# One transformer layer: attention, gated recurrence and a product-key expert layer

A Trainium2 kernel in Tile, and a series of changes to it. Each change is traced through the code, then its result is given.

The layer computes modulated norms, windowed attention, a gated recurrence and an expert layer over 128 blocks of 128 experts, splitting fp32 operands into high and low parts for the matmuls. During key selection, `ahead` loads, splits and multiplies expert blocks below `NSP` and stores their activations in `d_ge`, while `staged` writes the selection weights to `d_G`. The final loop runs `stages(j)` over `order`: it loads a block four places ahead, splits it, weighs it, and accumulates it in six PSUM banks. Beside this, `step()` drives a chain of gathers on the Pool queue with dot products and sums on DVE. Tiles rotate through fixed slots per tag (`raw` 4, `whi` and `wlo` 3, `vr` 3, `yb` 6, `gat` 6), and a slot is free again when the last access of its tile is done.

## The inputs

The reference program's inputs, by name, type and shape:

~~~text
x_prompt: float32 [1, 512, 1024]
x_sample: float32 [8, 1, 1024]
cache_kv_w128: float32 [1, 8, 128, 2, 8, 64]
cache_kv_w512: float32 [1, 8, 512, 2, 8, 64]
cache_kv_w2048: float32 [1, 8, 1024, 2, 8, 64]
state_hgrn: float32 [1, 8, 8, 128, 128]
c_prompt: float32 [1, 1024]
c_sample: float32 [8, 1024]
w_ada: float32 [1, 1024, 6144]
b_ada: float32 [1, 6144]
norm1_w: float32 [1, 1024]
norm2_w: float32 [1, 1024]
w_in: float32 [1, 1024, 10752]
q_norm_w: float32 [1, 64]
k_norm_w: float32 [1, 64]
hg_lb_logits: float32 [2, 1024]
hg_norm_w: float32 [1, 128]
w_br_a: float32 [1, 512, 1024]
w_br_b: float32 [1, 1024, 1024]
w_o: float32 [1, 1024, 1024]
w_peer_q: float32 [1, 1024, 2048]
peer_subkeys: float32 [1, 2, 128, 128]
peer_u: float32 [1, 16384, 1024]
peer_v: float32 [1, 16384, 1024]
~~~

## The kernel

This version passes the check below. Parts that the changes do not touch are left out, as marked.

~~~python
from contextlib import ExitStack
from functools import partial
import numpy as np
import concourse.bass as bass
import concourse.tile as tile
from concourse import mybir
from concourse.masks import make_identity
from concourse._compat import with_exitstack
F32 = mybir.dt.float32
F32R = mybir.dt.float32r
BF16 = mybir.dt.bfloat16
I32 = mybir.dt.int32
U32 = mybir.dt.uint32
U8 = mybir.dt.uint8
AF = mybir.ActivationFunctionType
ALU = mybir.AluOpType
AX = mybir.AxisListType
PSUM = bass.MemoryType.PSUM
DRAM = bass.MemoryType.DRAM
P = 128
D = 1024
KC = D // P
NT = 512
NS = 8
N = NT + NS
NH = N // 2
EPS = 1e-6
NEG = -1.0e30
LEVELS = (64, 32, 16, 8, 4, 2, 1)
NSP = 52
UAHEAD = 2
MO = (2,) * 8 + (0,) * 8
MH = (0,) * 8
NB = 3 * P
NCAND = 4 * 16 + 12 * 4
GI = 4
SPANS = ((0, 0, 64, 256), (0, 32, 96, 320), (64, 64, 128, 416), (64, 96, 128, 480))
RAW = 4
LAG = 4
PLAIN = (0, 1)
GT = ((0,),(1,),(2,),(3,),(),(4,),(5,),(6,))
GL = (7,)
HD = (1, 3, 5, 7)
QKV = 12
QB = 1
NB_ = dict(sq=1, rs=2, shi=2, slo=2)
GU = (0, 1, 2, 4, 5, 6, 8, 9, 10, 12, 13, 14)
# ... lines 48 to 72 left out
def layer(ctx, tc, A, O, K):
    nc = tc.nc
    act, dve, pool, pe, dma, dma2 = nc.scalar, nc.vector, nc.gpsimd, nc.tensor, nc.sync, nc.sync
    cp = ctx.enter_context(tc.tile_pool(name="cp", bufs=1))
    dr = ctx.enter_context(tc.tile_pool(name="dr", bufs=1, space=DRAM))
    ident = cp.tile([P, P], F32, name="ident")
    make_identity(nc, ident)
    eps = cp.tile([P, 1], F32, name="eps")
    pool.memset(eps, EPS)
    ones_d = cp.tile([P, P], F32, name="ones_d")
    pool.memset(ones_d, 1.0 / D)
    iota = cp.tile([P, P], F32, name="iota")
    cols = cp.tile([P, 84], F32, name="cols")
    modsT = cp.tile([P, 48, 10], F32, name="modsT")
    cT = cp.tile([P, KC, 10], F32, name="cT")
    c20 = cp.tile([P, KC, 20], F32R, name="c20")
    a1 = cp.tile([P, KC, 9], F32, name="a1")
    a2 = cp.tile([P, KC, 9], F32, name="a2")
    lb = cp.tile([P, 8], F32, name="lb")
    oml = cp.tile([P, 8], F32, name="oml")
    wq8 = cp.tile([P, 1], F32, name="wq8")
    d_x = dr.tile([4, P, D], F32, name="d_x")
    d_xs = dr.tile([NS, D], F32, name="d_xs")
    d_g2 = dr.tile([10, D], F32, name="d_g2")
    d_s = dr.tile([KC, 2, P, N], F32, name="d_s")
    d_q = dr.tile([NS, 3, 512], F32, name="d_q")
    d_kv = dr.tile([NS, 3, 2, 512], F32, name="d_kv")
    d_hv = dr.tile([8, NS, P], F32, name="d_hv")
    d_h2 = dr.tile([NS, D], F32, name="d_h2")
    d_si = dr.tile([NS, 8, 16], I32, name="d_si")
    d_sg = dr.tile([NS, 8, 16], F32, name="d_sg")
    d_ge = dr.tile([NSP, P, NB], F32, name="d_ge")
    d_G = dr.tile([NB // 32, P, P * 32], F32, name="d_G")
    def col(i):
        return cols[:, i:i + 1]
    C_B, C_N1, C_N2, C_L0, C_L1, C_Q, C_K, C_HG = 0, 48, 56, 64, 72, 80, 81, 82
    def split(hi, lo, src, eng=None, first=None):
        if first:
            first.tensor_copy(hi, src)
        else:
            act.activation(hi, src, AF.Copy)
        return (eng or dve).tensor_tensor(out=lo, in0=src, in1=hi.bitcast(F32), op=ALU.subtract)
    psums = ExitStack()
    pP = psums.enter_context(tc.tile_pool(name="pP", bufs=2, space=PSUM))
    banks = [psums.enter_context(tc.tile_pool(name="pA", bufs=4, space=PSUM))]
    wp = ctx.enter_context(tc.tile_pool(name="wp", bufs=3, side="right"))
    yb = ctx.enter_context(tc.tile_pool(name="yb", bufs=1, side="right"))
    mix = ExitStack()
    xp = mix.enter_context(tc.tile_pool(name="xp", bufs=1, side="right"))
    hs_ = ExitStack()
    fp = hs_.enter_context(tc.tile_pool(name="fp", bufs=1))
    def bank(name="pa"):
        return banks[-1].tile([P, 512], F32, tag="pa", name=name)
    def pair_bank():
        return pP.tile([P, 2, 512], F32, tag="pp", name="pp")
    def half(ps):
        return ps[:, :, :NH]
    def two(t):
        return t.rearrange("p (s n) -> p s n", s=2)
    def yblk(name):
        return yb.tile([P, N], F32, tag="yb", name=name, bufs=6)
    def wtile(tag, dt, bufs=3, pl=None):
        return (pl or wp).tile([P, KC * P], dt, tag=tag, name=tag, bufs=bufs)
    def wload(src, kc, width, eng=None, first=None, pl=None, bufs=(RAW, 3)):
        raw = wtile("raw", F32, bufs[0], pl)
        r = raw[:, :kc * width].rearrange("p (k c) -> p k c", k=kc)
        dma.dma_start(r, src)
        hi, lo = wtile("whi", F32R, bufs[1], pl), wtile("wlo", F32R, bufs[1], pl)
        n = kc * width
        split(hi[:, :n], lo[:, :n], raw[:, :n], eng, first)
        return [x[:, :n].rearrange("p (k c) -> p k c", k=kc) for x in (hi, lo)]
    def proj(src, kc, xhi, xlo, eng=None, w=None):
        whi, wlo = w or wload(src, kc, P, eng)
        ps = pair_bank()
        for k in range(kc):
            first, last = k == 0, k == kc - 1
            for w, x, n in ((whi, xhi, 0), (whi, xlo, 1), (wlo, xhi, 2)):
                for s in range(2):
                    pe.matmul(ps[:, s, :NH], w[:, k, :], x[:, k, s * NH:(s + 1) * NH],
                              start=first and n == 0, stop=last and n == 2)
        return ps
    def mods(slabs, pl=None, between=None):
        def columns(s, pb):
            n = 10 if pl and 1 in PLAIN else 20
            ps, pt = pb[:, :256], pb[:, 256:]
            mrow = yblk("mrow")[:n, :256]
            act.activation(mrow, ps[0:n, :256], AF.Copy)
            for i in range(2):
                pe.transpose(out=pt[:, i * n:i * n + n], in_=mrow[:, i * P:(i + 1) * P], identity=ident[:n, :n])
# ... lines 162 to 168 left out
        for s in slabs:
            pb = bank("pm") if pl else pair_bank()[:, 0]
            for k2 in (1, 0):
                src = A["w_ada"][s, k2]
                if pl and k2 in PLAIN:
                    raw = wtile("raw", F32, 6, pl).rearrange("p (k c) -> p k c", k=4)
                    dma.dma_start(raw, src)
                    for k in range(4):
                        pe.matmul(pb[0:10, :256], cT[:, k2 * 4 + k, :], raw[:, k, :], start=k2 == 1 and k == 0,
                                  stop=k2 == 0 and k == 3)
                    continue
                whi, wlo = wload(src, 4, 256, pool if k2 and not pl else None, None, pl, (6 if pl else RAW, 3))
                for k in range(4):
                    kk = k2 * 4 + k
                    pe.matmul(pb[0:20, :256], c20[:, kk, :], whi[:, k, :], start=k2 == 1 and k == 0, stop=False)
                    pe.matmul(pb[0:10, :256], c20[:, kk, 0:10], wlo[:, k, :], start=False, stop=k2 == 0 and k == 3)
            if between and last:
                between()
                between = None
# ... lines 188 to 191 left out
    def gain(a, sc0, w0, c0=0, n=KC):
        dve.scalar_tensor_tensor(out=a[:, c0:c0 + n], in0=modsT[:, sc0 + c0:sc0 + c0 + n, 0:9], scalar=1.0,
                                 in1=cols[:, w0 + c0:w0 + c0 + n, None].to_broadcast([P, n, 9]),
                                 op0=ALU.add, op1=ALU.mult)
    def modulate_samples(hs, a, sh0, hi, lo):
        dve.tensor_mul(hs, hs, a[:, :, 1:9])
        dve.tensor_add(hs, hs, modsT[:, sh0:sh0 + 8, 1:9])
        split(hi[:, :, NT:], lo[:, :, NT:], hs)
    def modulate_chunk(c, t, x, rs, a, sh0, hi, lo, eng):
        dve.scalar_tensor_tensor(out=t, in0=x, scalar=a[:, c, 0:1], in1=rs[:, :NT], op0=ALU.mult, op1=ALU.mult)
        dve.tensor_scalar(t, t, modsT[:, sh0 + c, 0:1], None, op0=ALU.add)
        split(hi[:, c, :NT], lo[:, c, :NT], t, eng)
    hT_hi = fp.tile([P, KC, N], F32R, name="hT_hi")
    hT_lo = fp.tile([P, KC, N], F32R, name="hT_lo")
    with tc.tile_pool(name="st", bufs=1) as st:
        dma.dma_start(cT, A["cT"])
        sg = st.tile([P, KC, 10], F32, name="sg")
        act.activation(sg, cT, AF.Sigmoid)
        dve.tensor_mul(cT, cT, sg)
        act.activation(c20[:, :, 0:10], cT, AF.Copy)
        dve.tensor_tensor(out=c20[:, :, 10:20], in0=cT, in1=c20[:, :, 0:10].bitcast(F32), op=ALU.subtract)
        xT = st.tile([P, KC, N], F32, name="xT")
        hs = st.tile([P, KC, NS], F32, name="hs")
        rs = st.tile([P, N], F32, name="rs")
        def small():
            dma.dma_start(cols[:, :83], A["cols"])
            nc.scalar.dma_start(iota, K["iota"])
            dve.tensor_scalar(wq8, col(C_Q), 0.125, None, op0=ALU.mult)
        def norms():
# ... lines 221 to 223 left out
            for c in range(KC):
                sq = st.tile([P, N], F32, tag="sq", name="sq", bufs=2)
# ... lines 226 to 231 left out
            dve.tensor_tensor(out=hs, in0=xT[:, :, NT:], in1=rs[:, None, NT:].to_broadcast([P, KC, NS]), op=ALU.mult)
        for s in mods((0, 4, 1, 5, 2, 6, 3, 7), st, small):
            if s == 0:
                norms()
            if s >= 4:
                gain(a1, 8, C_N1, 2 * s - 8, 2)
                for c in (2 * s - 8, 2 * s - 7):
                    modulate_chunk(c, xT[:, c, :NT], xT[:, c, :NT], rs, a1, 0, hT_hi, hT_lo, pool if c % 2 else dve)
        modulate_samples(hs, a1, 0, hT_hi, hT_lo)
    att = xp.tile([P, 4, N], F32, name="att")
    ph_ = ExitStack()
    hb = ph_.enter_context(tc.tile_pool(name="hb", bufs=1))
    def hblk(name):
        return hb.tile([P, N], F32, tag="hb", name=name, bufs=12)
    def wcol(c0):
        return A["w_in"][c0 // P]
# ... lines 248 to 254 left out
        def finish():
            for s in range(2):
                ps = bank("pn")
                for i, t in enumerate(parts):
                    pe.matmul(ps[:, :NH], lhsT, t[:, s * NH:(s + 1) * NH], start=i == 0, stop=i == len(parts) - 1)
                act.activation(rs[:, s * NH:(s + 1) * NH], ps[:, :NH], AF.Sqrt, bias=eps)
            dve.reciprocal(rs, rs)
            dve.scalar_tensor_tensor(out=x, in0=x, scalar=w, in1=rs, op0=ALU.mult, op1=ALU.mult)
        return finish
    def r4(t):
        return t[:, :NT].rearrange("p (j r) -> p r j", r=4)
    mx = hb.tile([P, 8], F32, name="mx", bufs=1)
    e0 = hb.tile([P, 8], F32, name="e0", bufs=1)
    e1 = hb.tile([P, 8], F32, name="e1", bufs=1)
# ... lines 269 to 277 left out
    with tc.tile_pool(name="at", bufs=2) as at:
        m0 = at.tile([P, 4, NT], BF16, name="m0", bufs=1)
        m12 = at.tile([P, 256], F32, name="m12", bufs=1)
        bd_ = at.tile([P, P], F32, name="bd_", bufs=1)
        bd = at.tile([P, P], F32R, name="bd", bufs=1)
        pool.dma_start(m0, K["m0"].rearrange("p (r s) -> p r s", r=4))
        dma2.dma_start(m12, K["m12"])
        dma2.dma_start(bd_, K["bd"])
        act.activation(bd, bd_, AF.Copy)
        kvo = (O["kv0"], O["kv1"], O["kv2"])
        slabs = mods(range(8, 24))
        for hp in range(4):
            q, k, v, vtm = {}, {}, {}, {}
            for g in range(3):
                for t, dst, w in ((0, q, wq8), (1, k, col(C_K)), (2, v, None)):
                    ps = proj(wcol(t * 1536 + g * 512 + hp * P), KC, hT_hi, hT_lo)
                    x = at.tile([P, N], F32, tag="qkv", name="x", bufs=QKV)
                    act.activation(two(x), half(ps), AF.Copy)
                    if t:
                        finish()
                    if w is not None:
                        finish = norm_bc(x, bd, w, lambda n, dt: at.tile([P, N], dt, tag=n, name=n, bufs=NB_[n]))
                    dst[g] = x
                vt = at.tile([P, 4, P], F32, tag=f"vt{g}", name="vt", bufs=1)
                pv = bank("pv")
                for r in range(4):
                    pe.transpose(out=pv[:, r * P:(r + 1) * P],
                                 in_=v[g][:, r * P:(r + 1) * P] if g == 0 else r4(v[g])[:, r], identity=ident)
                act.activation(vt.rearrange("p r c -> p (r c)"), pv, AF.Copy)
                vtm[g] = vt
                for i, src in ((0, k[g]), (1, v[g])):
# ... lines 309 to 312 left out
                qt = at.tile([NS, 3, P], F32, tag="qt", name="qt", bufs=2)
# ... lines 314 to 316 left out
            qs_, ks_ = ([at.tile([P, NT], F32R, tag=f"{n}{hh}", name=n, bufs=QB) for hh in range(2)] for n in ("qs", "ks"))
            k_lo = at.tile([P, NT], F32R, tag="k_lo", name="k_lo", bufs=QB)
            for hh in range(2):
                b, o = (slice(64 * i, 64 * i + 64) for i in (hh, 1 - hh))
                for t, x in ((qs_[hh], q[0]), (ks_[hh], k[0])):
                    act.activation(t[b], x[b, :NT], AF.Copy)
                pool.tensor_tensor(out=qs_[hh][o], in0=q[0][b, :NT], in1=qs_[hh][b].bitcast(F32), op=ALU.subtract)
                dve.tensor_copy(ks_[hh][o], ks_[hh][b].bitcast(F32))
                pool.tensor_tensor(out=k_lo[b], in0=k[0][b, :NT], in1=ks_[hh][b].bitcast(F32), op=ALU.subtract)
            for r in range(4):
                po = bank("po")
                for hh in range(2):
# ... lines 329 to 335 left out
                    sm = at.tile([P, 768], F32, tag="sm", name="sm")
                    st4 = at.tile([P, 4], F32, tag="st4", name="st4", bufs=4)
# ... lines 338 to 343 left out
                    rl = at.tile([P, 1], F32, tag="rl", name="rl", bufs=4)
                    dve.reciprocal(rl, st4[:, 3:4])
                    dve.tensor_scalar(sm, sm, rl, None, op0=ALU.mult)
                    pt = at.tile([P, 544], F32, tag="pt", name="pt")
# ... lines 348 to 362 left out
    def decode_attention(da, hp_):
        caches = (A["cache_kv_w128"], A["cache_kv_w512"], A["cache_kv_w2048"])
        dil, nrow = (1, 4, 16), (128, 128, 67)
        def taps(b, i, g, name):
            t = da.tile([P, 512], F32, tag="tap", name=name, bufs=4)
            n = 128 if g < 2 else 64
            src = caches[g][0, b, :, i].rearrange("(t d) h e -> t d (h e)", d=dil[g])[:, 0]
            dma2.dma_start(t[:n], src)
            if g == 2:
                dma2.dma_start(t[64:67], d_kv[b, :, i])
            return t
        sc = da.tile([P, 3, 64], F32, name="sc", bufs=1)
        for b in range(NS):
            for g in range(3):
                kt = taps(b, 0, g, "kt")
                n = nrow[g]
                qb = da.tile([P, 512], F32, tag="qb", name="qb", bufs=2)
# ... lines 380 to 383 left out
                pr = da.tile([P, 512], F32, tag="pr", name="pr", bufs=1)
# ... lines 385 to 391 left out
        pr = da.tile([64, 323], F32, name="pr2", bufs=1)
        s4 = da.tile([64, 4], F32, name="s4", bufs=1)
# ... lines 394 to 402 left out
        pw = da.tile([P, 3, 64], F32, name="pw", bufs=1)
# ... lines 404 to 406 left out
        one_v = da.tile([P, 1], F32, name="one_v", bufs=1)
# ... lines 408 to 419 left out
    hg = mix.enter_context(tc.tile_pool(name="hgo", bufs=1, side="right")).tile([P, KC, N], F32, name="hg")
    with tc.tile_pool(name="da", bufs=2) as da, tc.tile_pool(name="hgp", bufs=2) as hp_:
        lv = hp_.tile([P, 9 * 64], U8, name="lv", bufs=1)
        reset = hp_.tile([P, NT], BF16, name="reset", bufs=1)
        ones_v = hp_.tile([P, P], F32, name="ones_v", bufs=1)
        pool.memset(ones_v, 1.0 / P)
        pool.dma_start(reset, K["reset"])
        def t2(name, bufs=None):
            return hp_.tile([P, N], F32, tag="t2", name=name, bufs=14)[:, :NT]
        w = hp_.tile([P, 9 * 64], F32, name="w", bufs=1)
        dma2.dma_start(w, K["lv"])
        dve.tensor_copy(lv, w)
        def t128(t):
            return t[:, :NT].rearrange("p (a c) -> p a c", c=P)
        def gates(c):
            for i in range(2):
                ps = proj(wcol(8704 + i * D + c * P), KC, hT_hi, hT_lo)
                y = yblk("y")
                act.activation(two(y), half(ps), AF.Sigmoid)
                dma2.dma_start(d_s[c, i], y)
        for h in range(8):
            if h == 4:
                decode_attention(da, hp_)
            def hcol(i):
                return wcol(4608 + i * D + h * P)
# ... lines 445 to 481 left out
            vs = hp_.tile([NS, P], F32, tag="vs", name="vs")
# ... lines 483 to 525 left out
            for a in range(4):
# ... lines 527 to 532 left out
                new = hp_.tile([P, P], F32, tag="state", name="state", bufs=2)
# ... lines 534 to 540 left out
            ss = hp_.tile([P, NS, P], F32, tag="ss", name="ss", bufs=1)
            dma2.dma_start(ss, A["state_hgrn"][h])
            vb = hp_.tile([P, NS, P], F32, tag="vb", name="vb", bufs=1)
# ... lines 544 to 551 left out
            ob = hp_.tile([P, N], F32, tag="t2", name="ob", bufs=14)
            act.activation(ob[:, :NT], po, AF.Copy)
            dve.tensor_copy(ob[:, NT:], pos[:, :NS])
            norm_bc(ob, ones_v, col(C_HG), lambda n, dt: hp_.tile([P, N], dt, tag="t2", name=n, bufs=14))()
# ... lines 556 to 564 left out
    xp2 = hs_.enter_context(tc.tile_pool(name="xp2", bufs=1))
    yp = mix.enter_context(tc.tile_pool(name="yp", bufs=1, side="right"))
    a_hi = xp2.tile([P, 4, N], F32R, name="a_hi")
    a_lo = xp2.tile([P, 4, N], F32R, name="a_lo")
    g_hi = xp2.tile([P, KC, N], F32R, name="g_hi")
    g_lo = xp2.tile([P, KC, N], F32R, name="g_lo")
    y_hi = yp.tile([P, KC, N], F32R, name="y_hi")
    y_lo = yp.tile([P, KC, N], F32R, name="y_lo")
# ... lines 573 to 589 left out
    lp2 = ctx.enter_context(tc.tile_pool(name="lp2", bufs=1))
    h_hi = lp2.tile([P, KC, N], F32R, name="h_hi")
    h_lo = lp2.tile([P, KC, N], F32R, name="h_lo")
    h3 = lp2.tile([P, D], F32, name="h3")
    accs = lp2.tile([NS, D], F32, name="accs")
    sel3 = lp2.tile([P, 3, 8, 16], F32, name="sel3")
    idx3 = lp2.tile([P, P], I32, name="idx3")
    one = lp2.tile([P, 1], F32, name="one")
    pool.memset(one, 1.0)
    idx_s = lp2.tile([P, 8], I32, name="idx_s")
    g_s = lp2.tile([P, 8], F32, name="g_s")
    d_s8 = lp2.tile([P, 8], F32, name="d_s8")
    by16 = lp2.tile([P, NS], F32, name="by16")
    dve.tensor_reduce(out=by16, in_=ident.rearrange("p (b j) -> p b j", j=16), op=ALU.add, axis=AX.X)
    d3 = lp2.tile([P, P], F32, name="d3")
    tks = ExitStack()
    tk = tks.enter_context(tc.tile_pool(name="tk", bufs=1))
    lps = ExitStack()
    lp = lps.enter_context(tc.tile_pool(name="lp", bufs=1))
    xT = lp.tile([P, KC, N], F32, name="x1T")
    skT = tk.tile([P, 2, P], F32, name="skT")
    dma2.dma_start(skT, A["skT"])
    pr = [bank("pr") for _ in range(2)]
    def squares(c):
        sq = yblk("sq")
        act.activation(sq, xT[:, c], AF.Square)
        for s in range(2):
            pe.matmul(pr[s][:, :NH], ones_d, sq[:, s * NH:(s + 1) * NH], start=c == 0, stop=c == KC - 1)
    for c in range(KC):
# ... lines 619 to 624 left out
        xc = lp.tile([P, N], F32, tag="xc", name="xc", bufs=3)
# ... lines 626 to 635 left out
    sp = ctx.enter_context(tc.tile_pool(name="sp", bufs=1, side="right"))
    acc3 = sp.tile([P, D], F32, name="acc3")
# ... lines 638 to 644 left out
    def wq_load(i):
        raws[i] = wtile("raw", F32, RAW)
        dma.dma_start(raws[i].rearrange("p (k c) -> p k c", k=KC), A["w_peer_q"][i])
    def wq_split(i):
        hi, lo = wtile("whi", F32R), wtile("wlo", F32R)
        split(hi, lo, raws.pop(i), pool)
        wq.append([x.rearrange("p (k c) -> p k c", k=KC) for x in (hi, lo)])
    wq_load(2)
    wq_load(3)
    def rows_out(dst, src, n):
        pt = pair_bank()
        for c in range(KC):
            pe.transpose(out=pt[:n, c // 4, c % 4 * P:(c % 4 + 1) * P], in_=src(c), identity=ident)
        t = lp.tile([P, D], F32, tag="xrow", name="xrow", bufs=2)
        act.activation(t[:n].rearrange("p (s n) -> p s n", s=2), pt[:n], AF.Copy)
        dma2.dma_start(dst, t[:n])
    for t in range(2):
        rows_out(d_x[t], lambda c: xT[:, c, t * P:(t + 1) * P], P)
    hs = lp.tile([P, KC, NS], F32, name="hs")
    ht = lp.tile([P, KC, P], F32, name="ht")
    dve.tensor_tensor(out=hs, in0=xT[:, :, NT:], in1=rs[:, None, NT:].to_broadcast([P, KC, NS]), op=ALU.mult)
    dve.tensor_mul(hs, hs, a2[:, :, 1:9])
    dve.tensor_add(hs, hs, modsT[:, 24:32, 1:9])
    act.activation(h_hi[:, :, NT:], hs, AF.Copy)
    def second(c, t):
        sh = modsT[:, 24 + c, 0:1]
        dve.scalar_tensor_tensor(out=h_lo[:, c, :NT], in0=t, scalar=sh, in1=h_hi[:, c, :NT].bitcast(F32), op0=ALU.add, op1=ALU.subtract)
        dve.tensor_scalar(ht[:, c], t[:, NB:NT], sh, None, op0=ALU.add)
    prev = None
    for c in range(KC):
# ... lines 675 to 677 left out
        if prev:
            second(*prev)
        else:
            dve.tensor_tensor(out=h_lo[:, :, NT:], in0=hs, in1=h_hi[:, :, NT:].bitcast(F32), op=ALU.subtract)
        prev = c, t
        if c in (1, 3):
            rows_out(d_x[2 + c // 2], lambda c_: xT[:, c_, (2 + c // 2) * P:(3 + c // 2) * P], P)
        elif c == 5:
            rows_out(d_xs, lambda c_: xT[:, c_, NT:], NS)
        elif c == 6:
            rows_out(d_g2, lambda c_: modsT[:, 40 + c_, :], 10)
    second(*prev)
    def tile3():
        p3 = pair_bank()
        for c in range(KC):
            pe.transpose(out=p3[:, c // 4, c % 4 * P:(c % 4 + 1) * P], in_=ht[:, c], identity=ident)
        act.activation(h3.rearrange("p (s n) -> p s n", s=2), p3, AF.Copy)
        rows_out(d_h2, lambda c: hs[:, c], NS)
    q0 = proj(None, KC, h_hi, h_lo, None, wq.pop(0))
    tile3()
    lps.close()
    tk1s = ExitStack()
    tk1 = tk1s.enter_context(tc.tile_pool(name="tk1", bufs=1))
    us, ut, ges = {}, {}, {}
    def load_u(i):
        t = wtile("raw", F32, RAW)
        dma.dma_start(t, A["uT"][i].rearrange("p k c -> p (k c)"))
        us[i] = t
    def split_u(i, eng):
        ur, u_hi, u_lo = us.pop(i), wtile("whi", F32R), wtile("wlo", F32R)
        split(u_hi, u_lo, ur, eng)
        ut[i] = [x.rearrange("p (k c) -> p k c", k=KC) for x in (u_hi, u_lo)]
    def dense(i):
        u_hi, u_lo = ut.pop(i)
        ph = bank("ph")
        for k in range(KC):
            for n, (w, x) in enumerate(((u_hi, h_hi), (u_hi, h_lo), (u_lo, h_hi))):
                pe.matmul(ph[:, :NB], w[:, k], x[:, k, :NB], start=k == 0 and n == 0, stop=k == KC - 1 and n == 2)
        ges[i] = ge = yblk("ge")[:, :NB]
        def gelu():
            act.activation(ge, ph[:, :NB], AF.Gelu_apprx_tanh)
            if i < NSP:
                nc.scalar.dma_start(d_ge[i], ge)
        return gelu
    done = [0, 0, 0]
    gelus = []
    def ahead(eng, wait=False):
        for k, f, n in ((2, load_u, 3), (1, lambda i: split_u(i, eng), 2)):
            while done[k] < min(NSP, done[0] + n):
                f(done[k])
                done[k] += 1
        if done[0] < NSP:
            gelus.append(dense(done[0]))
            done[0] += 1
            if not wait:
                gelus.pop(0)()
    def best16(n, x, vals, idx, size, tag, pools=None):
        y = (pools or tk1).tile([P, size], F32, tag=tag, name="y", bufs=2)
        dve.max(out=vals[:, 0:8], in_=x)
        dve.max_index(out=idx[:, 0:8], in_max=vals[:, 0:8], in_values=x)
        dve.match_replace(out=y[:n], in_to_replace=vals[:, 0:8], in_values=x, imm_value=-3.0e38)
        dve.max(out=vals[:, 8:16], in_=y[:n])
        dve.max_index(out=idx[:, 8:16], in_max=vals[:, 8:16], in_values=y[:n])
    def candidates(out, v1, v2, n, T):
        for a0, na, nb, o in ((0, 4, 16, 0), (4, 12, 4, 64)):
            dve.tensor_tensor(out=out[:, :, o:o + na * nb].rearrange("p t (a b) -> p t a b", b=nb),
                              in0=v1[:, :, a0:a0 + na, None].to_broadcast([n, T, na, nb]),
                              in1=v2[:, :, None, :nb].to_broadcast([n, T, na, nb]), op=ALU.add)
    def resolve(n, H, pos_, ix_, out, pools, bufs):
        pp = pools.tile([P, 2, H, 16], U32, tag=f"pp{H}", name="pp", bufs=bufs)
        pf = pools.tile([P, 3, H, 16], F32, tag=f"pf{H}", name="pf", bufs=bufs)
        far = pools.tile([P, H, 16], U8, tag=f"far{H}", name="far", bufs=bufs)
        dve.tensor_scalar(far[:n], pos_, 64, None, op0=ALU.is_ge)
        for p, (near, away) in enumerate(((4, 2), (15, 3))):
            op = ALU.bitwise_and if p else ALU.logical_shift_right
            e3 = pools.tile([P, H, 16, 16], BF16, tag=f"e3{H}", name="e3", bufs=bufs)
            dve.tensor_scalar(pp[:n, 0], pos_, near, None, op0=op)
            dve.tensor_scalar(pp[:n, 1], pos_, away, None, op0=op)
            dve.tensor_copy(pf[:n, p], pp[:n, 0])
            dve.tensor_scalar(pf[:n, 2], pp[:n, 1], 0.0 if p else -12.0, None, op0=ALU.add)
            dve.copy_predicated(pf[:n, p], far[:n], pf[:n, 2])
            pb = pools.tile([P, H, 16], BF16, tag=f"pb{H}", name="pb", bufs=bufs)
# ... lines 760 to 767 left out
    def weights(n, H, w, pools):
        sm = pools.tile([P, 2, H], F32, tag=f"sm{H}", name="sm")
        dve.tensor_reduce(out=sm[:n, 0], in_=w, op=ALU.add, axis=AX.X)
        dve.reciprocal(sm[:n, 1], sm[:n, 0])
        dve.tensor_tensor(out=w, in0=w, in1=sm[:n, 1, :, None].to_broadcast([n, H, 16]), op=ALU.mult)
    ssel = tk1.tile([64, 3, 1, 16], F32, name="ssel")
    qs = tk1.tile([P, 2, NS, 8], F32, name="qs")
    val = tk1.tile([P, 4, 8, 2, 16], F32, name="val")
    ix = tk1.tile([P, 4, 8, 2, 16], U32, name="ix")
    sval = tk1.tile([64, 2, 16], F32, name="sval")
    six = tk1.tile([64, 2, 16], U32, name="six")
    tk2s = ExitStack()
    tk2 = tk2s.enter_context(tc.tile_pool(name="tk2", bufs=1))
    def scores(i, q):
        h, p = divmod(i, 2)
        pt = bank("pt")
        for t in range(4):
            pe.matmul(pt[:, t * P:(t + 1) * P], q[:, t * P:(t + 1) * P], skT[:, p], start=True, stop=True)
        sc = tk2.tile([P, NT], F32, tag="sc", name="sc", bufs=4)
        act.activation(sc, pt, AF.Copy)
        return h, p, sc
    def best_keys(h, p, sc):
        for t in (3, 0, 1, 2):
            best16(P, sc[:, t * P:(t + 1) * P], val[:, t, h, p], ix[:, t, h, p], P, "y1", tk2)
    before = None
    for i in range(16):
        if i + 4 < 16:
            wq_load(i + 4)
        elif i > 12:
            load_u(i - 13)
            done[2] += 1
        ps = proj(None, KC, h_hi, h_lo, None, wq.pop(0)) if i else q0
        if i < 14:
            wq_split(i + 2)
        else:
            split_u(i - 14, pool)
            done[1] += 1
        q = yblk("q")
        act.activation(two(q), half(ps), AF.Copy)
        pool.tensor_copy(qs[:, i % 2, :, i // 2], q[:, NT:])
        if before:
            best_keys(*scores(*before))
        before = i, q
    ahead(pool)
    best_keys(*scores(*before))
    pt = bank("pt")
    for p in range(2):
        pe.matmul(pt[:64, p * P:(p + 1) * P], qs[:, p].rearrange("e b h -> e (b h)"), skT[:, p], start=True, stop=True)
    sc = tk2.tile([P, NT], F32, tag="sc", name="sc", bufs=4)
    act.activation(sc[:64, :256], pt[:64, :256], AF.Copy)
    ahead(pool)
    for p in range(2):
        best16(64, sc[:64, p * P:(p + 1) * P], sval[:, p], six[:, p], P, "y1", tk2)
    tk2s.close()
    def choose(n, H, v1, v2, ix_, top, pos, out):
        cand = tk1.tile([P, H, NCAND], F32, tag=f"cand{H}", name="cand", bufs=1)[:n]
# ... lines 824 to 834 left out
    def choose_tile(t, sel):
        top = tk1.tile([P, 8, 16], F32, tag="top", name="top", bufs=1)
        pos = tk1.tile([P, 8, 16], U32, tag="pos", name="pos", bufs=1)
        yield from choose(P, 8, val[:, t, :, 0], val[:, t, :, 1], lambda p: ix[:, t, :, p], top, pos, lambda i: sel[:, i])
    steps = [0, 0]
    def gather(tab, idx):
        t = sp.tile([P, D], F32, tag="gat", name="gat", bufs=6)
        pool.indirect_dma_start(out=t, out_offset=None, in_=A[tab][0], in_offset=bass.IndirectOffsetOnAxis(ap=idx, axis=0))
        return t
    def chosen_samples():
        stop_ = tk1.tile([64, 1, 16], F32, name="stop_")
        spos = tk1.tile([64, 1, 16], U32, name="spos")
        yield from choose(64, 1, sval[:, None, 0], sval[:, None, 1], lambda p: six[:, None, p], stop_, spos, lambda i: ssel[:, i])
        sidx = tk1.tile([64, 16], I32, name="sidx")
        dve.scalar_tensor_tensor(out=sidx, in0=ssel[:, 1, 0], scalar=128.0, in1=ssel[:, 2, 0], op0=ALU.mult, op1=ALU.add)
        dma.dma_start(d_si.rearrange("b h k -> (b h) k"), sidx)
        dma.dma_start(d_sg.rearrange("b h k -> (b h) k"), ssel[:, 0, 0])
        dma.dma_start(idx_s, d_si.rearrange("b h (i k) -> (b h i) k", i=2))
        dma.dma_start(g_s, d_sg.rearrange("b h (i k) -> (b h i) k", i=2))
    pend = []
    def later(f, lag=LAG):
        pend.append(f)
        while len(pend) > lag:
            pend.pop(0)()
    def chosen(n, nb, idx, h, dots, g, acc):
        junk = sp.tile([P, D], BF16, tag="junk", name="junk", bufs=1)
        def dot(s, ug):
            dve.scalar_tensor_tensor(out=junk, in0=ug, scalar=1.0, in1=h, op0=ALU.mult, op1=ALU.mult,
                                     accum_out=dots[:, s:s + 1])
            if s % nb == nb - 1:
                sl = slice(s + 1 - nb, s + 1)
                act.activation(dots[:, sl], dots[:, sl], AF.Gelu_apprx_tanh)
                dve.tensor_mul(dots[:, sl], dots[:, sl], g[:, sl])
        def add(s, vg):
            if s == 0:
                dve.tensor_scalar(acc, vg, dots[:, 0:1], None, op0=ALU.mult)
            else:
                dve.scalar_tensor_tensor(out=acc, in0=vg, scalar=dots[:, s:s + 1], in1=acc, op0=ALU.mult, op1=ALU.add)
        for su in range(n + nb + LAG):
            sv = su - nb - LAG
# ... lines 875 to 879 left out
    def chain():
        yield from chosen(P, 16, idx3, h3, d3, sel3[:, 0].rearrange("p h k -> p (h k)"), acc3)
        hb = sp.tile([P, D], F32, tag="gat", name="hb", bufs=6)
        for b in range(NS):
            nc.scalar.dma_start(hb[16 * b:16 * b + 16], d_h2[b:b + 1].to_broadcast([16, D]))
        acc_s = sp.tile([P, D], F32, tag="gat", name="acc_s", bufs=6)
        yield from chosen(8, 8, idx_s, hb, d_s8, g_s, acc_s)
        def total():
            for d in range(2):
                ps = bank("psum")
                pe.matmul(ps[:NS], by16, acc_s[:, d * 512:(d + 1) * 512], start=True, stop=True)
                act.activation(accs[:, d * 512:(d + 1) * 512], ps[:NS], AF.Copy)
        later(total)
        later(lambda: None, 0)
    sparse = chain()
    n_sparse = P + 16 + LAG + 16 + LAG
    def step():
        steps[1] += 1
        return next(sparse, 0) is None
    for k, _ in enumerate(choose_tile(3, sel3)):
        if k % 3 == 0:
            ahead(pool)
    dve.scalar_tensor_tensor(out=idx3, in0=sel3[:, 1].rearrange("p h k -> p (h k)"), scalar=128.0,
                             in1=sel3[:, 2].rearrange("p h k -> p (h k)"), op0=ALU.mult, op1=ALU.add)
    gp_ = ExitStack()
    gp = gp_.enter_context(tc.tile_pool(name="gp", bufs=1))
    oas, obs, pgs, sels, stages_ = {}, {}, {}, {}, {}
    def new_sel():
        return tk1.tile([P, 3, 8, 16], F32, tag="sel", name="sel", bufs=1)
    def turn(t, sel):
        pt = bank("pt")
        for i in range(3):
            pe.transpose(out=pt[:, i * P:(i + 1) * P], in_=sel[:, i].rearrange("p h k -> p (h k)"), identity=ident)
        sels[t] = tk1.tile([P, 3, P], F32, tag="selT", name="selT", bufs=2)
        act.activation(sels[t].rearrange("p i n -> p (i n)"), pt[:, :384], AF.Copy)
    def one_hots(g):
        t, n = g // 32, g % 32 * 4
        oas[g], obs[g] = (gp.tile([P, 4, P], F32, tag=x, name=x, bufs=3) for x in ("oa", "ob"))
        for o, i in ((oas[g], 2), (obs[g], 1)):
            dve.tensor_tensor(out=o, in0=iota[:, None, :].to_broadcast([P, 4, P]),
                              in1=sels[t][:, i, n:n + 4, None].to_broadcast([P, 4, P]), op=ALU.is_equal)
    def weighed(g):
        t, n = g // 32, g % 32 * 4
        for j in range(4):
            act.activation(oas[g][:, j], oas[g][:, j], AF.Copy, scale=sels[t][:, 0, n + j:n + j + 1])
    def spread(g):
        if g % 2 == 0:
            pgs[g // 2] = pair_bank()
        oa, ob = oas.pop(g), obs.pop(g)
        for j in range(4):
            pe.matmul(pgs[g // 2][:, g % 2, j * P:(j + 1) * P], oa[:, j], ob[:, j], start=True, stop=True)
    def staged(b):
        if b % 4 == 0:
            stages_[b // 4] = gp.tile([P, P, 32], F32, tag="stage", name="stage", bufs=2)
        st = stages_[b // 4]
        n0 = b % 4 * 8
        act.activation(st[:, :, n0:n0 + 8].rearrange("p i n -> p n i"), pgs.pop(b).rearrange("p s (n i) -> p (s n) i", i=P), AF.Copy)
        if b % 4 == 3:
            nc.scalar.dma_start(d_G[b // 4], st.rearrange("p i n -> p (i n)"))
    sel = new_sel()
    for k, _ in enumerate(choose_tile(0, sel)):
        if k % 3 == 0:
            ahead(pool)
    turn(0, sel)
    one_hots(0)
    one_hots(1)
    ahead(dve)
    weighed(0)
    for b in range(48):
        t, b_ = divmod(b, 16)
        if b_ == 0:
            sel = new_sel() if t < 2 else None
            pieces, n_pieces = (choose_tile(t + 1, sel), 16) if t < 2 else (chosen_samples(), 9)
            got = 0
        while got < n_pieces * (b_ + 1) / 14:
            got += 1
            next(pieces, None)
# ... lines 957 to 961 left out
        for s in range(2):
# ... lines 963 to 967 left out
            spread(g)
            if s == 0 and gelus:
                gelus.pop(0)()
            if s == 0 and b:
                staged(b - 1)
        if b_ in GU:
            ahead(dve, True)
        if b % 2:
            step()
    staged(47)
    while gelus:
        gelus.pop(0)()
    while done[0] < NSP:
        ahead(dve)
    gp_.close()
    tk1s.close()
    tks.close()
    psums.close()
    pacc = ctx.enter_context(tc.tile_pool(name="pacc", bufs=1, space=PSUM))
    banks.append(ctx.enter_context(tc.tile_pool(name="pH", bufs=2, space=PSUM)))
    vp = ctx.enter_context(tc.tile_pool(name="vp", bufs=2))
    acc = [pacc.tile([P, 512], F32, name=f"acc{i}") for i in range(6)]
    def b32(t):
        return t.rearrange("p (b n) -> p b n", n=32)
    cs, vr, vs, gts = {}, {}, {}, {}
    def load(i):
        if i < NSP:
            ges[i] = yblk("ge")[:, :NB]
            dma.dma_start(ges[i], d_ge[i])
        else:
            load_u(i)
        if i % GI == 0:
            gts[i // GI] = vp.tile([P, NB // 32, GI * 32], F32, tag=f"gt{i >= NSP}", name="gt", bufs=2)
            dma.dma_start(gts[i // GI], d_G[:, :, i * 32:(i + GI) * 32].rearrange("b p x -> p b x"))
        vr[i] = vp.tile([P, D], F32, tag="vr", name="vr", bufs=3)
        dma.dma_start(vr[i], A["peer_v"][0, i * P:(i + 1) * P])
    def split_v(i):
        vs[i] = [vp.tile([P, D], F32R, tag=n, name=n, bufs=3) for n in ("vhi", "vlo")]
        split(*vs[i], vr.pop(i), dve)
    def weighted(i):
        ge = ges[i]
        dve.tensor_mul(b32(ge), b32(ge), gts[i // GI][:, :, (i % GI) * 32:(i % GI + 1) * 32])
        cs[i] = [vp.tile([P, NB], F32R, tag=n, name=n, bufs=3) for n in ("chi", "clo")]
        act.activation(cs[i][0], ge, AF.Copy)
    def second_part(i):
        c_hi, c_lo = cs[i]
        dve.tensor_tensor(out=c_lo, in0=ges.pop(i), in1=c_hi.bitcast(F32), op=ALU.subtract)
    def out_block(i, first, last):
        c_hi, c_lo = cs.pop(i)
        v_hi, v_lo = vs.pop(i)
        for n, (a, b) in enumerate(((c_hi, v_hi), (c_hi, v_lo), (c_lo, v_hi))):
            for t in range(3):
                for d in range(2):
                    pe.matmul(acc[2 * t + d], a[:, t * P:(t + 1) * P], b[:, d * 512:(d + 1) * 512],
                              start=first and n == 0, stop=last and n == 2)
    order = sorted(range(P), key=lambda i: (i + 0.5) / NSP if i < NSP else (i - NSP + 0.5) / (P - NSP))
    pace = [2 if i < NSP else 3 for i in order]
    rows = [(k < P) + (20 <= k < 148) + (148 <= k < 156) + (160 <= k) for k in range(n_sparse)]
    before = steps[1]
    def stages(j):
        def at(k):
            return order[j + k] if 0 <= j + k < P else None
        if at(4) is not None:
            load(at(4))
        if at(3) is not None and at(3) >= NSP:
            split_u(at(3), dve)
        if at(2) is not None:
            split_v(at(2))
            if at(2) >= NSP:
                dense(at(2))()
        if at(1) is not None:
            second_part(at(1))
        if at(2) is not None:
            weighted(at(2))
        while j >= 0 and steps[1] < n_sparse and sum(rows[before:steps[1]]) < sum(rows[before:]) * sum(pace[:j + 1]) / sum(pace[:-4]):
            step()
        if j >= 0:
            out_block(at(0), j == 0, j == P - 1)
    for j in range(-4, P):
        stages(j)
    while step():
        pass
    order_.__exit__(None, None, None)
    def x_rows(src, n):
        x = sp.tile([P, D], F32, tag="gat", name="x", bufs=6)
        dma.dma_start(x[:n], src)
        return x
    g2b = vp.tile([P, D], F32, tag="vr", name="g2b", bufs=3)
# ... lines 1056 to 1066 left out
    for t in range(3):
        for d in range(2):
            cols_ = slice(d * 512, (d + 1) * 512)
            y = yblk("y")[:, :512]
            dve.tensor_mul(y, acc[2 * t + d], g2b[:, cols_])
            pool.tensor_tensor(out=y, in0=y, in1=xo[t][:, cols_], op=ALU.add)
            dma.dma_start(O["y_prompt"][t][:, cols_], y)
def blocks(w, width=P):
    rows, columns = w.shape
    return w.reshape(rows // P, P, columns // width, width).transpose(2, 1, 0, 3)
def laid_out(a):
    rows = [a[n].reshape(-1, P) for n in ("b_ada", "norm1_w", "norm2_w", "hg_lb_logits")]
    rows += [np.tile(a[n].reshape(1, -1), (1, 2)) for n in ("q_norm_w", "k_norm_w")] + [a["hg_norm_w"].reshape(1, P)]
# ... lines 1080 to 1092 left out
_OUTS = [("y_prompt", (4, P, D)), ("y_sample", (NS, D)), ("kv0", (2, 4, P, P + NS)), ("kv1", (2, 4, P, N)), ("kv2", (2, 4, P, N)),
         ("hgrn_p", (8, P, P)), ("hgrn_s", (8, P, NS, P))]
def as_returned(o):
    kv_p, kv_s = [], []
    for g in range(3):
        t = o[f"kv{g}"].transpose(3, 0, 1, 2).reshape(-1, 2, 8, 64)
        kv_p.append(t[None, None, :-NS])
        kv_s.append(t[None, -NS:, None])
    res = [o["y_prompt"].reshape(1, NT, D), o["y_sample"][:, None], *kv_p, o["hgrn_p"][None, None], *kv_s, o["hgrn_s"].transpose(2, 0, 1, 3)[None]]
    return tuple(np.ascontiguousarray(v) for v in res)
def kernel(**inputs):
# ... lines 1104 to 1107 left out
    for name, a in laid_out({n: np.asarray(v) for n, v in inputs.items()}).items():
        arrays["in_" + name] = a
        A[name] = nc.dram_tensor("in_" + name, a.shape, mybir.dt.from_np(a.dtype), kind="ExternalInput").ap()
    for name, a in shape_constants().items():
        arrays["c_" + name] = a
        K[name] = nc.dram_tensor("c_" + name, a.shape, mybir.dt.from_np(a.dtype), kind="ExternalInput").ap()
    for name, shape in _OUTS:
        O[name] = nc.dram_tensor("out_" + name, shape, F32, kind="ExternalOutput").ap()
# ... lines 1116 to 1120 left out
~~~

## The check

Each version is built for the chip and then run in the instruction-level simulator with its race detector on. The run must end, and the outputs must be finite and agree with the reference within bounds. A version can fail by a data race (a PSUM bank conflict among them), a semaphore race, a deadlock, NaN or inf, wrong values, a read of memory that it has not written, or a refusal by the build. The simulator fills memory that was never written with NaN and refuses most reads of bytes that still belong to an earlier tile. Tile gives a tile its slot at its first write; tiles of one tag take their slots in the order in which the code first writes them, while other ready work may be reordered; a deadlock over slots is found when the kernel is built.

## Change 1, to the kernel above

~~~diff
--- before.py
+++ after.py
@@ -933,7 +933,7 @@
             stages_[b // 4] = gp.tile([P, P, 32], F32, tag="stage", name="stage", bufs=2)
         st = stages_[b // 4]
         n0 = b % 4 * 8
-        act.activation(st[:, :, n0:n0 + 8].rearrange("p i n -> p n i"), pgs.pop(b).rearrange("p s (n i) -> p (s n) i", i=P), AF.Copy)
+        act.activation(st[:, :, n0:n0 + 8], pgs.pop(b).rearrange("p s (n i) -> p i (s n)", i=P), AF.Copy)
         if b % 4 == 3:
             nc.scalar.dma_start(d_G[b // 4], st.rearrange("p i n -> p (i n)"))
     sel = new_sel()
@@ -972,23 +972,15 @@
                 staged(b - 1)
         if b_ in GU:
             ahead(dve, True)
-        if b % 2:
+        if b % 4 == 3:
             step()
     staged(47)
     while gelus:
         gelus.pop(0)()
-    while done[0] < NSP:
-        ahead(dve)
     gp_.close()
     tk1s.close()
     tks.close()
-    psums.close()
-    pacc = ctx.enter_context(tc.tile_pool(name="pacc", bufs=1, space=PSUM))
-    banks.append(ctx.enter_context(tc.tile_pool(name="pH", bufs=2, space=PSUM)))
     vp = ctx.enter_context(tc.tile_pool(name="vp", bufs=2))
-    acc = [pacc.tile([P, 512], F32, name=f"acc{i}") for i in range(6)]
-    def b32(t):
-        return t.rearrange("p (b n) -> p b n", n=32)
     cs, vr, vs, gts = {}, {}, {}, {}
     def load(i):
         if i < NSP:
@@ -1001,6 +993,17 @@
             dma.dma_start(gts[i // GI], d_G[:, :, i * 32:(i + GI) * 32].rearrange("b p x -> p b x"))
         vr[i] = vp.tile([P, D], F32, tag="vr", name="vr", bufs=3)
         dma.dma_start(vr[i], A["peer_v"][0, i * P:(i + 1) * P])
+    order = sorted(range(P), key=lambda i: (i + 0.5) / NSP if i < NSP else (i - NSP + 0.5) / (P - NSP))
+    for i in order[:4]:
+        load(i)
+    while done[0] < NSP:
+        ahead(dve)
+    psums.close()
+    pacc = ctx.enter_context(tc.tile_pool(name="pacc", bufs=1, space=PSUM))
+    banks.append(ctx.enter_context(tc.tile_pool(name="pH", bufs=2, space=PSUM)))
+    acc = [pacc.tile([P, 512], F32, name=f"acc{i}") for i in range(6)]
+    def b32(t):
+        return t.rearrange("p (b n) -> p b n", n=32)
     def split_v(i):
         vs[i] = [vp.tile([P, D], F32R, tag=n, name=n, bufs=3) for n in ("vhi", "vlo")]
         split(*vs[i], vr.pop(i), dve)
@@ -1027,7 +1030,7 @@
     def stages(j):
         def at(k):
             return order[j + k] if 0 <= j + k < P else None
-        if at(4) is not None:
+        if j >= 0 and at(4) is not None:
             load(at(4))
         if at(3) is not None and at(3) >= NSP:
             split_u(at(3), dve)
@@ -1043,7 +1046,7 @@
             step()
         if j >= 0:
             out_block(at(0), j == 0, j == P - 1)
-    for j in range(-4, P):
+    for j in range(-3, P):
         stages(j)
     while step():
         pass
~~~

The change reorders the copy in `staged`, takes `step()` every fourth block, and issues the first four `load` calls before the last `ahead(dve)` calls and the PSUM pool switch. Two things are to be checked: whether both patterns in `staged` still pair each `pgs` element with its place in `st`, and whether the early `vr`, `raw` and `yb` tiles get slots without waiting on work queued behind them.

`spread` fills a pair bank so that s picks one of 2 groups and n one of 4 tokens of 128 columns i. The old patterns send (s, n, i) to `st[p, i, n0 + 4s + n]`. The new source walks i, then `(s n)` in 8 steps of 128, and `st[:, :, n0:n0 + 8]` walks i, then n. Each element keeps its place.

`order` begins 52, 0, 53, 1. The printed `ahead` calls before it number 2 + 6 + 6 + 1 + 36 = 51 (16 pieces per `choose_tile`, every third), so `done` is [51, 52, 52] and no `load_u` is left. Blocks 52 and 53 take 2 of 4 `raw` slots; blocks 0 and 1 take 2 of 6 `yb` slots.

The fourth `vr` tile has 3 slots and waits for `split_v(52)` in `stages(-2)`. Between them ACT and DVE have `dense(51)`, already split, and `split_u(52)`, whose load precedes the waiting copy. The next `nc.sync` load is `load(order[4])` in `stages(0)`, so nothing needed lies behind the wait and the slot comes free.

Verdict: it passes the check.

Result: the version passed the check.

## Change 2, on top of change 1

~~~diff
--- before.py
+++ after.py
@@ -27,7 +27,7 @@
 EPS = 1e-6
 NEG = -1.0e30
 LEVELS = (64, 32, 16, 8, 4, 2, 1)
-NSP = 52
+NSP = 56
 UAHEAD = 2
 MO = (2,) * 8 + (0,) * 8
 MH = (0,) * 8
@@ -1023,7 +1023,6 @@
                 for d in range(2):
                     pe.matmul(acc[2 * t + d], a[:, t * P:(t + 1) * P], b[:, d * 512:(d + 1) * 512],
                               start=first and n == 0, stop=last and n == 2)
-    order = sorted(range(P), key=lambda i: (i + 0.5) / NSP if i < NSP else (i - NSP + 0.5) / (P - NSP))
     pace = [2 if i < NSP else 3 for i in order]
     rows = [(k < P) + (20 <= k < 148) + (148 <= k < 156) + (160 <= k) for k in range(n_sparse)]
     before = steps[1]
~~~

The change raises `NSP` from 52 to 56 and drops the second, identical computation of `order`. Two things are to be checked: whether the `load_u` and `split_u` calls left to the final `ahead(dve)` loop can get `raw` slots while the early `load` calls hold theirs, and whether every `d_ge` block below the new `NSP` is written before `load` reads it.

`order` now begins 56, 0, 57, 1. The printed `ahead` calls so far number 2 + 6 + 6 + 1 + 36 = 51 (16 pieces per `choose_tile`, every third), so `done` is [51, 52, 53] and the final loop still calls `load_u` for 53, 54 and 55. Blocks 52, 56 and 57 hold 3 of 4 `raw` slots, so 53 finds one. For `d_ge`, that loop stores 51 to 55 before `stages` loads them; the early loads read only 0 and 1.

What decides is `vr` with `bufs=3`: the copy of `load(1)` is the fourth. It waits for `split_v(56)` in `stages(-2)`. In code order on ACT that stands behind `split_u(53)`, which needs `load_u(53)`. That load is behind the waiting copy on `nc.sync`, and the issuing sequencer takes a DMA's wait (the Trainium skill, "DMA: Bandwidth & Descriptors"). The circle is closed.

DVE stops at the same split, so no `dot` follows: 4 `gat` tiles kept by `LAG = 4` and 2 new gathers fill 6 slots, and a third gather in `stages(0)` waits too.

Verdict: it deadlocks.

Result: the version deadlocked.

~~~text
DeadlockException: Deadlock detected!
Tile gat_16069 (needed by I-16072, InstDMACopy from kernel.py::842) is waiting for a slot of tag 'gat' (without tag= or offset=, a tile's tag is its name) of pool 'sp' (bufs=6); all of that tag's slots are held by gat_15108, gat_15332, gat_15547, gat_15758, gat_16059, gat_16064.
Tile vr_15789 (needed by I-15790, InstDMACopy from kernel.py::995) is waiting for a slot of tag 'vr' (without tag= or offset=, a tile's tag is its name) of pool 'vp' (bufs=3); all of that tag's slots are held by vr_15775, vr_15781, vr_15785.
If the tiles on a line above must be live at the same time, raise bufs= for their tag or give some of them another tag.
  line 1118, in kernel: with tile.TileContext(nc) as tc:
~~~

## Change 3, on top of change 1

~~~diff
--- before.py
+++ after.py
@@ -27,7 +27,7 @@
 EPS = 1e-6
 NEG = -1.0e30
 LEVELS = (64, 32, 16, 8, 4, 2, 1)
-NSP = 52
+NSP = 56
 UAHEAD = 2
 MO = (2,) * 8 + (0,) * 8
 MH = (0,) * 8
@@ -982,22 +982,25 @@
     tks.close()
     vp = ctx.enter_context(tc.tile_pool(name="vp", bufs=2))
     cs, vr, vs, gts = {}, {}, {}, {}
-    def load(i):
+    def load_products(i):
         if i < NSP:
             ges[i] = yblk("ge")[:, :NB]
             dma.dma_start(ges[i], d_ge[i])
         else:
             load_u(i)
+    def load(i):
         if i % GI == 0:
             gts[i // GI] = vp.tile([P, NB // 32, GI * 32], F32, tag=f"gt{i >= NSP}", name="gt", bufs=2)
             dma.dma_start(gts[i // GI], d_G[:, :, i * 32:(i + GI) * 32].rearrange("b p x -> p b x"))
         vr[i] = vp.tile([P, D], F32, tag="vr", name="vr", bufs=3)
         dma.dma_start(vr[i], A["peer_v"][0, i * P:(i + 1) * P])
     order = sorted(range(P), key=lambda i: (i + 0.5) / NSP if i < NSP else (i - NSP + 0.5) / (P - NSP))
-    for i in order[:4]:
+    for i in order[:3]:
         load(i)
     while done[0] < NSP:
         ahead(dve)
+    for i in order[:3]:
+        load_products(i)
     psums.close()
     pacc = ctx.enter_context(tc.tile_pool(name="pacc", bufs=1, space=PSUM))
     banks.append(ctx.enter_context(tc.tile_pool(name="pH", bufs=2, space=PSUM)))
@@ -1023,14 +1026,14 @@
                 for d in range(2):
                     pe.matmul(acc[2 * t + d], a[:, t * P:(t + 1) * P], b[:, d * 512:(d + 1) * 512],
                               start=first and n == 0, stop=last and n == 2)
-    order = sorted(range(P), key=lambda i: (i + 0.5) / NSP if i < NSP else (i - NSP + 0.5) / (P - NSP))
     pace = [2 if i < NSP else 3 for i in order]
     rows = [(k < P) + (20 <= k < 148) + (148 <= k < 156) + (160 <= k) for k in range(n_sparse)]
     before = steps[1]
     def stages(j):
         def at(k):
             return order[j + k] if 0 <= j + k < P else None
-        if j >= 0 and at(4) is not None:
+        if j >= -1 and at(4) is not None:
+            load_products(at(4))
             load(at(4))
         if at(3) is not None and at(3) >= NSP:
             split_u(at(3), dve)
~~~

The change raises `NSP` to 56, splits `load` into `load_products` and `load`, and issues three early `load` calls before the final `ahead(dve)` loop and their products after it. Two things are to be checked: whether the `raw` and `yb` tiles of both phases get slots in code order, and whether each entry of `order` gets both loads once, before `split_u`, `split_v` and `weighted` use it.

`order` begins 56, 0, 57, 1, and the three early loads take exactly the 3 `vr` slots, so no copy on `nc.sync` waits for a `vr` slot there. After 51 `ahead` calls `done` is [51, 52, 53]: the final loop calls `load_u` for 53, 54, 55 while block 52 holds the fourth `raw` slot. The loop's splits of 52 to 55 free them in that order, and 56 and 57 follow from `load_products`. In `yb`, each `ge` of blocks 51 to 55 is free after its store to `d_ge`, and block 0 then takes one of 6.

Early calls cover `order[:3]` in both functions; `j >= -1` adds `order[3]` at `stages(-1)` and one entry per stage up to `order[127]` at j = 123. Every entry gets each load once.

`split_u(56)` runs in `stages(-3)`, after its product load. `split_v(56)` in `stages(-2)` frees the `vr` slot that `load(1)` takes in `stages(-1)`, and each later load takes the slot freed one stage before. 56 is a multiple of `GI`, so block 56 brings `gts[14]` before `weighted` reads it.

Verdict: it passes the check.

Result: the version passed the check.

## Change 4, on top of change 3

~~~diff
--- before.py
+++ after.py
@@ -995,7 +995,7 @@
         vr[i] = vp.tile([P, D], F32, tag="vr", name="vr", bufs=3)
         dma.dma_start(vr[i], A["peer_v"][0, i * P:(i + 1) * P])
     order = sorted(range(P), key=lambda i: (i + 0.5) / NSP if i < NSP else (i - NSP + 0.5) / (P - NSP))
-    for i in order[:3]:
+    for i in order[:4]:
         load(i)
     while done[0] < NSP:
         ahead(dve)
~~~

The change widens the early `load` loop from three to four entries of `order`, leaving the `load_products` loop and the condition in `stages` as they are. Two things are to be checked: whether a fourth early `vr` tile can get one of three slots without blocking the `ahead(dve)` work after it, and whether calling `load` for `order[3]` both early and in `stages(-1)` leaves valid `vr` and `gts` entries.

`vr` has `bufs=3`, and the early loop now asks for 56, 0, 57 and 1. The first reader of any of them is `split_v(56)` in `stages(-2)`, so the copy for block 1 waits for that. After 51 `ahead` calls `done` is [51, 52, 53], and the loop behind the copy issues `load_u(53)`, `load_u(54)`, `load_u(55)` on the same `nc.sync`.

The second `ahead(dve)` runs `split_u(53)`, and ACT and DVE queues are strict FIFO (the Trainium skill, "PSUM — Partial Sum Buffer"). In code order `split_v(56)` is behind `split_u(53)`, which needs `load_u(53)`, which is behind the copy for block 1, which needs `split_v(56)`. No step can go first. `dot` on DVE is behind the same split: 4 `gat` tiles kept by `LAG = 4` plus 2 new gathers fill 6 slots, and a third gather waits.

The second call of `load(1)` in `stages(-1)` puts a new tile in `vr[1]` before `split_v(1)` pops it, and 1 % `GI` is not 0, so `gts` stays. That place wastes a tile but keeps data valid; the circle is met earlier.

Verdict: it deadlocks.

Result: the version deadlocked.

~~~text
DeadlockException: Deadlock detected!
Tile gat_16071 (needed by I-16074, InstDMACopy from kernel.py::842) is waiting for a slot of tag 'gat' (without tag= or offset=, a tile's tag is its name) of pool 'sp' (bufs=6); all of that tag's slots are held by gat_15108, gat_15332, gat_15547, gat_15758, gat_16061, gat_16066.
Tile vr_15781 (needed by I-15782, InstDMACopy from kernel.py::996) is waiting for a slot of tag 'vr' (without tag= or offset=, a tile's tag is its name) of pool 'vp' (bufs=3); all of that tag's slots are held by vr_15773, vr_15777, vr_15779.
If the tiles on a line above must be live at the same time, raise bufs= for their tag or give some of them another tag.
  line 1122, in kernel: with tile.TileContext(nc) as tc:
~~~

## Change 5, on top of change 3

~~~diff
--- before.py
+++ after.py
@@ -995,11 +995,11 @@
         vr[i] = vp.tile([P, D], F32, tag="vr", name="vr", bufs=3)
         dma.dma_start(vr[i], A["peer_v"][0, i * P:(i + 1) * P])
     order = sorted(range(P), key=lambda i: (i + 0.5) / NSP if i < NSP else (i - NSP + 0.5) / (P - NSP))
-    for i in order[:3]:
+    for i in order[:4]:
         load(i)
     while done[0] < NSP:
         ahead(dve)
-    for i in order[:3]:
+    for i in order[:4]:
         load_products(i)
     psums.close()
     pacc = ctx.enter_context(tc.tile_pool(name="pacc", bufs=1, space=PSUM))
@@ -1032,7 +1032,7 @@
     def stages(j):
         def at(k):
             return order[j + k] if 0 <= j + k < P else None
-        if j >= -1 and at(4) is not None:
+        if j >= 0 and at(4) is not None:
             load_products(at(4))
             load(at(4))
         if at(3) is not None and at(3) >= NSP:
~~~

The change widens the early `load` and `load_products` loops from three to four entries of `order` and makes `stages` load from `j >= 0`. Two things are to be checked: whether the fourth early `vr` tile can get one of three slots without blocking the `ahead(dve)` work that follows, and whether every entry of `order` still gets `load` and `load_products` once, before its first use.

Four early `load` calls, for blocks 56, 0, 57 and 1, ask for four `vr` tiles on 3 slots. A slot comes back only when `split_v(56)` in `stages(-2)` has read its tile, so the fourth copy stands on `nc.sync` with its wait. Printed `ahead` calls total 51, which leaves `done` at [51, 52, 53] and puts `load_u(53)` to `load_u(55)` behind that copy on the same queue.

`load_u(53)` feeds `split_u(53)` in the second `ahead(dve)`. In code order on ACT and DVE that split comes before `split_v(56)`. So the `vr` copy needs `split_v(56)`, this needs `split_u(53)` out of the way, this needs `load_u(53)`, and this needs the `vr` copy to issue. Later DVE work stops too: with 4 `gat` tiles held back by `LAG = 4`, two more gathers use up 6 slots and the third in `stages(0)` waits for a `dot`.

Loads are counted right: `order[:4]` early, then `order[4]` at j = 0 to `order[127]` at j = 123, each once and ahead of its first use. The schedule still cannot be built.

Verdict: it deadlocks.

Result: the version deadlocked.

~~~text
DeadlockException: Deadlock detected!
Tile gat_16069 (needed by I-16072, InstDMACopy from kernel.py::842) is waiting for a slot of tag 'gat' (without tag= or offset=, a tile's tag is its name) of pool 'sp' (bufs=6); all of that tag's slots are held by gat_15108, gat_15332, gat_15547, gat_15758, gat_16059, gat_16064.
Tile vr_15781 (needed by I-15782, InstDMACopy from kernel.py::996) is waiting for a slot of tag 'vr' (without tag= or offset=, a tile's tag is its name) of pool 'vp' (bufs=3); all of that tag's slots are held by vr_15773, vr_15777, vr_15779.
If the tiles on a line above must be live at the same time, raise bufs= for their tag or give some of them another tag.
  line 1122, in kernel: with tile.TileContext(nc) as tc:
~~~
